# A change to a kernel

A Trainium2 kernel in raw Bass. Each change is traced through the code before it is run; then its result is given, and at the end why.

## The inputs

From the reference program:

~~~python
D_MODEL = 1024
BATCH = 1
SEQ = 1024
DEPTH = 1
DEC_BATCH = 8
DEC_SEQ = 4
PAST_LEN = 256
PAGE_SIZE = 128
MIX_WIDTH = D_MODEL
M_HEADS = 4
M_HEAD_DIM = MIX_WIDTH // 2 // M_HEADS
M_WIDTH = M_HEADS * M_HEAD_DIM
M_CHUNK = 64
A_HEADS = 8
A_HEAD_DIM = (MIX_WIDTH - M_WIDTH) // A_HEADS
A_WIDTH = A_HEADS * A_HEAD_DIM
IDX_HEADS = 8
IDX_DIM = 64
TOPK_MAX = 256
Q_BLOCK = 128
ROPE_THETA = 500000.0
ROT_FRACTION = 4
D_FF = -(-8 * D_MODEL // (3 * 256)) * 256
ALPHA = (2 * DEPTH) ** 0.25
BETA = (8 * DEPTH) ** -0.25
LN_EPS = 1e-5
IN_SPLITS = (M_WIDTH, M_WIDTH, M_WIDTH, M_WIDTH, M_HEADS, M_HEADS,
             A_WIDTH, A_WIDTH, A_WIDTH,
             IDX_HEADS * IDX_DIM, IDX_DIM, IDX_HEADS)
IN_DIM = sum(IN_SPLITS)
kernel_name = "hymba_mlstm_dsa_deepnorm_step"
_drawn_inputs = setup_inputs
def setup_inputs(seed: int = 0) -> dict:
    key = jax.random.key(seed)
    ks = jax.random.split(key, 24)
    n_pages = PAST_LEN // PAGE_SIZE
    n_used = DEC_BATCH * n_pages
    n_pool = n_used + n_used // 4
    nrm = lambda k, shape, scale: jax.random.normal(k, shape, jnp.float32) * scale
    f_bias = jnp.linspace(3.0, 6.0, M_HEADS, dtype=jnp.float32)
    b_gate = jnp.concatenate([nrm(ks[10], (DEPTH, M_HEADS), 0.1),
                              f_bias[None, :] + nrm(ks[11], (DEPTH, M_HEADS), 0.1)], axis=-1)
    return {
        "x_prompt": nrm(ks[0], (BATCH, SEQ, D_MODEL), 1.0),
        "x_sample": nrm(ks[1], (DEC_BATCH, DEC_SEQ, D_MODEL), 1.0),
        "cache_k": nrm(ks[2], (DEPTH, n_pool, PAGE_SIZE, A_HEADS, A_HEAD_DIM), 1.0),
        "cache_v": nrm(ks[3], (DEPTH, n_pool, PAGE_SIZE, A_HEADS, A_HEAD_DIM), 1.0),
        "cache_kidx": nrm(ks[4], (DEPTH, n_pool, PAGE_SIZE, IDX_DIM), 1.0),
        "state_C": nrm(ks[5], (DEPTH, DEC_BATCH, M_HEADS, M_HEAD_DIM, M_HEAD_DIM), 0.1),
        "state_n": nrm(ks[6], (DEPTH, DEC_BATCH, M_HEADS, M_HEAD_DIM), 0.1),
        "state_m": nrm(ks[7], (DEPTH, DEC_BATCH, M_HEADS), 1.0),
        "page_table": jax.random.permutation(ks[8], n_pool)[:n_used].reshape(DEC_BATCH, n_pages).astype(jnp.int32),
        "w_in": nrm(ks[9], (DEPTH, D_MODEL, IN_DIM), D_MODEL ** -0.5),
        "b_gate": b_gate,
        "w_out": nrm(ks[12], (DEPTH, MIX_WIDTH, D_MODEL), MIX_WIDTH ** -0.5 * BETA),
        "ln1_g": 1.0 + nrm(ks[13], (DEPTH, D_MODEL), 0.05),
        "ln1_b": nrm(ks[14], (DEPTH, D_MODEL), 0.02),
        "w_gate": nrm(ks[15], (DEPTH, D_MODEL, D_FF), D_MODEL ** -0.5),
        "w_up": nrm(ks[16], (DEPTH, D_MODEL, D_FF), D_MODEL ** -0.5),
        "w_down": nrm(ks[17], (DEPTH, D_FF, D_MODEL), D_FF ** -0.5 * BETA),
        "ln2_g": 1.0 + nrm(ks[18], (DEPTH, D_MODEL), 0.05),
        "ln2_b": nrm(ks[19], (DEPTH, D_MODEL), 0.02),
    }
def setup_inputs(seed=0):
    import zlib
    import numpy as np
    out = dict(_drawn_inputs(seed))
    spreads = {}
    factors = {'ln1_b': 2.748, 'ln2_b': 2.846}
    for name, (base, spread) in spreads.items():
        noise = np.random.default_rng([zlib.crc32(name.encode()), seed]).standard_normal(out[name].shape)
        drawn = base * np.exp(spread * noise) if base else spread * noise
        out[name] = __import__('jax').numpy.asarray(drawn.astype(out[name].dtype))
    for name, factor in factors.items():
        out[name] = (out[name] * factor).astype(out[name].dtype)
    return out
~~~

## The kernel

This version passes the check below. Parts that the changes do not touch are left out, as marked.

~~~python
import concourse.bass as bass
from concourse import mybir
from contextlib import ExitStack
F32 = mybir.dt.float32
F32R = mybir.dt.float32r
BF16 = mybir.dt.bfloat16
U8 = mybir.dt.uint8
I32 = mybir.dt.int32
ALU = mybir.AluOpType
ACT = mybir.ActivationFunctionType
P = 128
D = 1024
KD = D // P
SEQ = 1024
NB, NT = 8, 4
SMP = NB * NT
T = SEQ + SMP
TILES = SEQ // P + 1
LAST = TILES - 1
CH = T // 3
MH = 4
AH, AD = 8, 64
AW = AH * AD
PAGES = 2
PAST = PAGES * P
SC_W = PAST + SMP
TOPK, TOPK_S = 256, (PAST + NT) // 4
# ... lines 28 to 35 left out
NSM = IDX_D + 2 * MH + AH
# ... lines 37 to 39 left out
FIRST_SPARSE = TOPK // P
def rows(i):
    return SMP if i == LAST else P
def build(nc, x_prompt, x_sample, cache_k, cache_v, cache_kidx, state_C, state_n, state_m, page_table,
# ... lines 44 to 47 left out
          mv_dram, iw_dram, fm_dram):
    ctx = ExitStack()
    with ctx:
# ... lines 51 to 57 left out
        def take(n, name="buffer"):
            word = -(-top[0] // 8) * 8
            top[0] = word + n
            assert top[0] <= ARENA, top[0]
# ... lines 62 to 64 left out
        expand = sq[0:SMP, 4:6, :]
        rope = take(TILES * 32, "rope").rearrange("p (i c n) -> p i c n", c=2, n=16)
        small = take(64 + SMP * 2, "small")
        wsel_mask = small[:, 0:64].rearrange("p (g n) -> p g n", g=2)
        new_mask, new_mask_t = small[0:SMP, 64:96], small[0:SMP, 96:128]
# ... lines 70 to 72 left out
        iw = take(TILES * AH, "index_weights").rearrange("p (i h) -> p i h", h=AH)
        wcol = take(2, "sample_index_weights")
        wsel = take(2 * SMP, "sample_index_select").rearrange("p (g n) -> p g n", g=2)
# ... lines 76 to 81 left out
        scd = take(SC_W, "sample_scores")
        qbd = take(NB * 4 * SMP, "sample_queries").rearrange("p (q b n) -> p q b n", q=4, b=NB)
# ... lines 84 to 99 left out
        widths = [(i + 1) * P for i in range(TILES - 1)]
        n_sparse = LAST - FIRST_SPARSE
        score_flat = take(sum(widths[FIRST_SPARSE:]), "scores")
        score_at = top[0] - sum(widths[FIRST_SPARSE:])
        score, at = {}, 0
        for i in range(FIRST_SPARSE, TILES - 1):
            score[i] = score_flat[:, at:at + widths[i]]
            at += widths[i]
# ... lines 108 to 110 left out
        ropet = take(AH // 2 * 32, "rope_products")
# ... lines 112 to 115 left out
        assert work0 + 16 * KD <= XS0
        xs1 = put("xT_split", XS0, 2 * KD * T, F32R).rearrange("p (s k t) -> p s k t", s=2, k=KD)
        wsplit = [put(f"w_split{u}", at, 2 * KD * HALF, F32R).rearrange("p (s k n) -> p s k n", s=2, k=KD)
                  for u, at in enumerate((mixT_at, mkT_at))]
        wraw = [put(f"w_unit{u}", at, KD * HALF).rearrange("p (k n) -> p k n", k=KD)
                for u, at in enumerate((kT_at + 2048, iqT_at))]
# ... lines 122 to 128 left out
        relu = kT_flat[:, 0:4 * 512].rearrange("p (s n) -> p s n", s=4)
        relud = relu[:, 0:2, 0:SC_W]
        level = put("level", work0 + 128, 8, I32)[:, 0:n_sparse]
        level_f = level.bitcast(F32)
        flip = put("flip", work0 + 136, 8, I32)[:, 0:n_sparse]
        count = put("count", work0 + 144, 8)[:, 0:n_sparse]
        equal = put("equal", work0 + 160, SEQ, BF16)
        chosen_flat, chosen, at = put("chosen", kiT_at, sum(widths[FIRST_SPARSE:]), U8), {}, 0
        for i in range(FIRST_SPARSE, LAST):
            chosen[i] = chosen_flat[:, at:at + widths[i]]
            at += widths[i]
        running = put("running", kiT_at, SEQ)
        top[0] = work0
        v_tm = take(TILES * AW, "v").rearrange("p (i n) -> p i n", n=AW)
        work1 = top[0]
        psum = ctx.enter_context(nc.psum_tensor("bank", [P, 8 * 512], F32))
        PS = [psum[:, 512 * i:512 * i + 512] for i in range(8)]
        square_in = sem("square_in")
        const_in = sem("const_in")
        x_in = [sem(f"x_in{s}") for s in range(3)]
        x_low = sem("x_low")
        w_in_s, w_hi, w_lo = sem("w_in"), sem("w_hi"), sem("w_lo")
        wsm_in, wsm_hi, wsm_lo = sem("wsm_in"), sem("wsm_hi"), sem("wsm_lo")
        fstored = [sem(f"fstored{s}") for s in range(FST)]
        kix_in, gates_in = sem("kix_in"), sem("gates_in")
        wcol_in = sem("wcol_in")
        filled, freed = sem("filled"), sem("freed")
        roped, rope_step = sem("roped"), sem("rope_step")
        stored = [sem(f"stored{s}") for s in range(STG)]
        scored = sem("scored")
        causal_done = sem("causal_done")
        topk_step, topk_turn = sem("topk_step"), sem("topk_turn")
# ... lines 161 to 177 stand in the diff
            if i >= 2:
# ... lines 179 to 189 stand in the diff
        pos = {job: n for n, job in enumerate(jobs)}
        fm_no = {job: n for n, job in enumerate(j for j in jobs if j[0] == "fm")}
        unit_end = {}
        for n, j in enumerate(jobs):
            if j[0] == "tm" and j[1] != "ik":
                unit_end[unit_no[j[1], j[2]]] = n
            elif j[0] == "fm":
                unit_end[unit_no[j[1], j[2] // 2]] = n
        staged = [j for j in jobs if j[0] == "tm"]
        stage_no = {j: s for s, j in enumerate(staged)}
        rope_jobs = [j for j in staged if j[1] in ("iq", "ik", "ak", "aq")]
        rope_no = {j: r for r, j in enumerate(rope_jobs)}
        store_jobs = [j for j in staged if j[1] in ("ik", "ak", "av", "mv")]
        store_no, seen = {}, [0] * STG
        for j in store_jobs:
            seen[stage_no[j] % STG] += 1
            store_no[j] = seen[stage_no[j] % STG]
        idx_jobs = [j for j in jobs if j[0] == "idx"]
        idx_no = {j: r for r, j in enumerate(idx_jobs)}
        turned_into = dict(iq=iqT, ik=kiT, ak=kT, aq=qT)
        def tile_cols(i):
            return slice(i * P, i * P + rows(i))
        top[0] = work1
        masked = take(4 * SEQ, "attention_weights")
        probT = put("attention_weights_turned", iqT_at, 4 * SEQ).rearrange("p (s e j n) -> p s e j n", s=2, e=2, j=LAST)
        spread_inv = take(AW, "row_sums_spread")
        kraw_at = top[0]
        kraw = take(2 * PAGES * AW, "key_pages").rearrange("p (s j n) -> p s j n", s=2, j=PAGES)
        prob_s = take(2 * SC_W, "sample_weights").rearrange("p (g n) -> p g n", g=2)
        probT_s = take(2 * 3 * P, "sample_weights_turned").rearrange("p (g j n) -> p g j n", g=2, j=3)
        soft = take(8, "sample_softmax").rearrange("p (g n) -> p g n", g=2)
        lows = take(16, "row_minima").rearrange("p (s e c) -> p s e c", s=4, e=2)
        rowsum = take(2 * AH, "row_sums").rearrange("p (s h) -> p s h", s=2)
        rinv = take(2 * AH, "row_sums_inverted").rearrange("p (s h) -> p s h", s=2)
# ... lines 224 to 228 left out
        kT_new = put("kT_new", stage_at + 1568, 4 * SMP).rearrange("p (q n) -> p q n", q=4)
        dense01 = stage_flat[:, 0:3 * P]
        PAIRS = AH // 2
# ... lines 232 to 234 left out
        WIDE = sum(widths[i] > 512 for i, p in steps2)
        chunks = [-(-widths[i] // 512) for i, p in steps2]
# ... lines 237 to 246 left out
        def weights_slot(n, e):
            at = 2048 * (n % 2) + 1024 * e if n < WIDE else 1024 * (n % 4) + 512 * e
            return masked[:, at:at + (1024 if n < WIDE else 512)]
# ... lines 250 to 262 left out
        def pe_attention(pe):
            pe.wait_ge(freed, len(jobs))
            def scores(n):
                i, p = steps2[n]
                for c in range(chunks[n]):
# ... lines 268 to 270 left out
                    wd = min(512, widths[i] - 512 * c)
# ... lines 272 to 275 left out
            def turn(n):
# ... lines 277 to 285 left out
                if p == PAIRS - 1:
# ... lines 287 to 289 left out
                    for h in range(AH):
# ... lines 291 to 295 left out
            def free_turn_bank(t):
                if t >= 3 and turned_by_act(t - 3):
                    pe.wait_ge(att_left, act_turns(t - 3 + 1))
                elif t >= 3:
                    pe.wait_ge(att_right, t - 2 - act_turns(t - 2))
            def values(n):
# ... lines 302 to 304 left out
                done = turns_before[n] + len(turns[n])
                pe.wait_ge(att_left, act_turns(done))
                pe.wait_ge(att_right, done - act_turns(done))
# ... lines 308 to 326 left out
        def dve_attention(dve):
# ... lines 328 to 335 left out
            def mask(n):
# ... lines 337 to 341 left out
                for c in range(chunks[n]):
                    wd = min(512, widths[i] - 512 * c)
# ... lines 344 to 400 left out
        def act_attention(act):
            def weigh(n):
                i, p = steps2[n]
                o = order[i]
                for e in range(2):
# ... lines 406 to 409 left out
                    x = weights_slot(n, e)[:, 0:widths[i]]
# ... lines 411 to 440 left out
        def sp_attention(sp):
            sp.wait_ge(filled, len(jobs))
# ... lines 443 to 462 left out
        def load_page(sp, cache, b, j, dst, done):
            page = sp.value_load(ptab[0:1, b * PAGES + j:b * PAGES + j + 1], min_val=0, max_val=cache.shape[1] - 1)
            sp.dma_start(dst, cache[0, bass.ds(page, 1)].rearrange("a p h n -> (a p) (h n)")).then_inc(done, 16)
# ... lines 466 to 473 left out
        def sp_samples(sp):
            for b in (3, 2, 1, 0):
                i = min(i for i in score if sum(widths[FIRST_SPARSE:i + 1]) > b * PAGES * AW)
# ... lines 477 to 487 left out
        def pe_samples(pe):
# ... lines 489 to 510 left out
            def turn(g):
# ... lines 512 to 516 left out
                pe.transpose(PS[3][0:SMP, PAGES * P:3 * P], prob_s[:, g, PAST:SC_W], ident).then_inc(smp_turned, 1)
            def values(g):
# ... lines 519 to 526 left out
                pe.matmul(o, probT_s[0:SMP, g, 2, :], v_tm[0:SMP, LAST, :], start=False, stop=True, skip_group_check=True)\
# ... lines 528 to 542 left out
            for g in range(2):
                pe.matmul(PS[4 + g][:, 0:SC_W], expand[:, g, :], scd[0:SMP, :], start=True, stop=False, skip_group_check=True)
# ... lines 545 to 557 left out
        def act_samples(act):
# ... lines 559 to 569 left out
            def put_turned(g):
                act.wait_ge(smp_turned, g + 1)
                act.activation(probT_s[:, g, 0:2, :], PS[3][:, 0:2 * P].rearrange("p (j n) -> p j n", j=2), ACT.Copy)
                act.activation(probT_s[0:SMP, g, 2, :], PS[3][0:SMP, 2 * P:3 * P], ACT.Copy).then_inc(smp_put, 1)
# ... lines 574 to 588 left out
        def dve_samples(dve):
# ... lines 590 to 605 left out
            def take(g):
                dve.wait_ge(smp_oT, g + 1)
                for e in range(2):
                    lo, at = 64 * e, 3 * 512 + NT * e
                    src = psum[lo:lo + 64, at:at + 4 * (P + 2 * NT)].rearrange("p (q x) -> p q x", x=P + 2 * NT)[:, :, 0:P]\
                        .rearrange("p q (b y) -> p q b y", y=SMP)[:, :, :, 0:NT]
                    c = dve.tensor_copy(qT[lo:lo + 64, :, SEQ + 16 * g:SEQ + 16 * g + 16]
                                        .rearrange("p q (b t) -> p q b t", t=NT), src)
# ... lines 614 to 631 left out
        assert top[0] <= ARENA, top[0]
        assert scd_at + MH * 2 * VE <= gates_at
# ... lines 634 to 640 left out
        gls = take(MH * SMP, "state_decay_sample").rearrange("p (h t) -> p h t", h=MH)
        den = take(2 * 3 * MH, "denominator").rearrange("p (s r b e) -> p s r b e", s=2, r=3, b=2)
        assert top[0] <= work1
# ... lines 644 to 649 left out
        assert top[0] <= sample_end
# ... lines 651 to 658 left out
        mq = mixT[:, 0:MH, :]
# ... lines 660 to 679 left out
        def sp_rows(sp):
            sp.wait_ge(row_step, 3 + NB)
            sp.dma_start(m_prompt[0, 0, :].rearrange("(h n) -> h n", n=1), m_row[:, SEQ - 1:SEQ]).then_inc(m_stored, 16)
            sp.dma_start(m_sample[0].rearrange("b h -> h b"),
                         m_row[:, SEQ:T].rearrange("h (b t) -> h b t", b=NB)[:, :, NT - 1],
                         allow_slow_non_contiguous=True).then_inc(m_stored, 16)
        def sp_mlstm_loads(sp):
# ... lines 687 to 689 left out
            for n, dst in enumerate((mkT, mq)):
# ... lines 691 to 710 left out
        def dve_rows(dve):
# ... lines 712 to 728 left out
            for b in range(NB):
                c = slice(SEQ + NT * b, SEQ + NT * b + NT)
# ... lines 731 to 743 left out
            dve.tensor_tensor(g_row[:, SEQ:T].rearrange("h (c t) -> h c t", t=NT),
                              b_row[:, SEQ:T].rearrange("h (c t) -> h c t", t=NT),
                              m_prev[0:MH, LAST:LAST + NB].unsqueeze(2).to_broadcast([MH, NB, NT]), ALU.add)\
# ... lines 747 to 755 left out
        def act_columns(act):
            act.wait_ge(a_turned, 1)
            act.wait_ge(c_in, 16 * MH)
            for src, dst, func, scale in ((0, acol, ACT.Copy, 1.0), (CK * MH, emcol, ACT.Exp, -1.0)):
                act.activation(dst[:, 0:LAST, :], PS[3][:, src:src + LAST * MH].rearrange("p (c h) -> p c h", h=MH),
                               func, scale=scale)
                act.activation(dst[0:SMP, LAST, :], PS[3][0:SMP, src + LAST * MH:src + CK * MH], func, scale=scale)
# ... lines 763 to 777 left out
        def pe_mlstm(pe):
            def spread(n, part, h, j):
                if n >= SPREADS:
# ... lines 781 to 783 left out
                    elif h:
                        pe.wait_ge(cn_done, NB * h)
                elif n == SPREADS - 1:
# ... lines 787 to 789 left out
            def spread_samples():
                for part in range(2):
                    for h in range(MH):
                        mm = pe.matmul(PS[7][:, (MH * part + h) * SMP:(MH * part + h + 1) * SMP], head_row[:, h, :],
                                       (b_full, g_full)[part][:, SEQ:T], start=True, stop=True, skip_group_check=True)
                mm.then_inc(spread_ps, 1)
            def scores(n):
# ... lines 797 to 802 left out
                for h in range(MH):
                    mm = pe.matmul(PS[0][0:r, h * P:h * P + r], mkT[:, h, tile_cols(c)], mq[:, h, tile_cols(c)],
# ... lines 805 to 824 left out
            def sample_updates(h, j):
# ... lines 826 to 829 left out
                elif j == 1:
# ... lines 831 to 836 left out
            def outputs(n, e):
# ... lines 838 to 846 left out
                for i in range(2):
# ... lines 848 to 851 left out
                    if c == LAST:
                        for b in range(NB):
                            mm = pe.matmul(o, qblk[:, h, SMP * b:SMP * b + SMP], cn[:, h, b, :], start=False,
                                           stop=(b == NB - 1), skip_group_check=True)
                    elif c:
# ... lines 857 to 913 left out
        def act_mlstm(act):
# ... lines 915 to 922 left out
            def keys(n):
                c = ORD[n]
                act.wait_ge(k_ps, n + 1)
                if c == LAST:
                    act.wait_ge(ones_set, 4)
                    e = act.activation(kts[0:SMP, :, :], PS[1][0:SMP, :].rearrange("p (h n) -> p h n", h=MH), ACT.Copy)
# ... lines 929 to 964 left out
        def pool_mlstm(pool):
            pool.wait_ge(filled, len(jobs))
# ... lines 967 to 975 left out
            for h in range(MH):
                if h >= 2:
                    pool.wait_ge(us_ps, len(US) * (h - 1))
                w = wt[0:SMP, h, SEQ:T].rearrange("p (b t) -> p b t", t=NT)[:, :, NT - 1]
                pool.tensor_tensor(vblk[0:SMP, h % 2], mvx[0:SMP, LAST, h, :].unsqueeze(1).to_broadcast([SMP, NB, VE]),
                                   w.unsqueeze(2).to_broadcast([SMP, NB, VE]), ALU.mult).then_inc(vblk_done, 1)
        def dve_mlstm(dve):
# ... lines 983 to 987 left out
            def take_decays(n, h, j):
                dve.wait_ge(spread_ps, n + 1)
                dve.tensor_copy(gl[:, h, 4 * j:4 * j + 4], spread_bank(n).rearrange("p (c t) -> p c t", t=P)[:, :, P - 1])
                dve.tensor_tensor(qg[:, h, 512 * j:512 * j + 512], spread_bank(n), mq[:, h, 512 * j:512 * j + 512], ALU.mult)\
                    .then_inc(spread_taken, 1)
            def take_samples():
# ... lines 994 to 996 left out
                b = PS[7][0:SMP, 0:MH * SMP].rearrange("p (h t) -> p h t", h=MH)
                dve.tensor_tensor(wt[0:SMP, :, SEQ:T], b, new_mask_t.unsqueeze(1).to_broadcast([SMP, MH, SMP]), ALU.add)
                g = PS[7][:, MH * SMP:2 * MH * SMP].rearrange("p (h t) -> p h t", h=MH)
                for h in range(MH):
                    q = qblk[:, h, :].rearrange("p (b n) -> p b n", n=SMP + NT)[:, :, 0:NT]
                    dve.tensor_tensor(q, g[:, h, :].rearrange("p (b t) -> p b t", t=NT),
                                      mq[:, h, SEQ:T].rearrange("p (b t) -> p b t", t=NT), ALU.mult)
# ... lines 1004 to 1028 left out
            def carry_samples(h, j):
# ... lines 1030 to 1032 left out
                for b in range(lo, hi):
                    t = NT * b + NT - 1
# ... lines 1035 to 1053 left out
            def gate(n):
# ... lines 1055 to 1057 left out
                dve.tensor_tensor(mq[:, :, tile_cols(c)], PS[6].rearrange("p (h n) -> p h n", h=MH)[:, :, 0:r],
# ... lines 1059 to 1100 left out
        assert WD0 + 2 * D <= XS0 and GS1 >= 768 + KD * T and SILU0 + 3 * CH <= W0 and ST0 + 192 <= W0
        xs = put("x_split", XS0, 2 * KD * T, F32R).rearrange("p (s k t) -> p s k t", s=2, k=KD)
        gs = [put(f"gate_up_split{u}", at, 4 * KD * P, F32R).rearrange("p (s w k n) -> p s w k n", s=2, w=2, k=KD)
              for u, at in enumerate((GS0, GS1))]
# ... lines 1105 to 1117 left out
        wo = [put(f"out_weight_split{h}", at, 2 * KD * 512, F32R).rearrange("p (k s n) -> p k s n", k=KD, s=2)
              for h, at in enumerate((W0, W1))]
        wo_raw = [put(f"out_weight{h}", at, 2 * KD * 512).rearrange("p (k s n) -> p k s n", k=KD, s=2)[:, :, 1, :]
                  for h, at in enumerate((W0, W1))]
# ... lines 1122 to 1150 left out
        def sp_out(sp):
# ... lines 1152 to 1157 left out
            for dst, src in ((gain_col, ln1_g), (bias_col, ln1_b)):
                sp.dma_start(dst, src[0].rearrange("(k p) -> p k", p=P), allow_slow_non_contiguous=True)\
# ... lines 1160 to 1169 left out
        def pe_product(pe, h, i, between=None):
# ... lines 1171 to 1173 left out
            for k in range(KD):
# ... lines 1175 to 1181 left out
                if between and k == 3:
                    between()
# ... lines 1184 to 1198 left out
        def mix_low(eng, i, done):
            for j in range(2):
                k = slice(4 * j, 4 * j + 4)
                eng.wait_ge(mix_hi, 2 * i + j + 1)
                eng.tensor_tensor(mix(i, 1)[:, k, :], mixT[:, k, tile_cols(i)], mix(i, 0)[:, k, :].bitcast(F32), ALU.subtract)\
                    .then_inc(done, 1)
# ... lines 1205 to 1338 left out
        def pe_ffn(pe):
            def gate(g, u, first=False):
                pe.wait_ge(g_lo, g * 2 + (u + 2))
                for c in range(3):
# ... lines 1343 to 1347 left out
                    for w in range(2):
                        for k in range(KD):
# ... lines 1350 to 1354 left out
                            if ahead and k in (3, 7):
                                pe_x1(pe, ahead.pop(0))
# ... lines 1357 to 1431 left out
        def pool_ffn(pool):
            def low(g, u):
                pool.wait_ge(g_hi, g * 2 + (u + 1))
                pool.tensor_tensor(gs[u][:, 1], graw, gs[u][:, 0].bitcast(F32), ALU.subtract).then_inc(g_lo, 1)
# ... lines 1436 to 1439 left out
            low(0, 0)
            pool_x1(pool)
            with pool.Fori(0, GROUPS - 1) as g:
                low(g, 1)
                low(g + 1, 0)
                low_down(g)
            low(GROUPS - 1, 1)
# ... lines 1447 to 1587 left out
            pe_samples(pe)
            pe_columns(pe)
            pe.sem_inc(gu_ps, 6)
            pe.sem_inc(d_ps, 3 * MD)
            pe_mlstm(pe)
            pe_phase5(pe)
        def act_rest(act):
            act_attention(act)
            act_samples(act)
            act_columns(act)
            act_mlstm(act)
            act_phase5(act)
        def pool_rest(pool):
            pool_mlstm(pool)
            pool_phase5(pool)
        def dve_rest(dve):
            dve_rows(dve)
            dve_attention(dve)
            dve_samples(dve)
            dve_mlstm(dve)
            dve_phase5(dve)
        block = ctx.enter_context(nc.Block())
        @block.sync
        def _(sp):
            sp.dma_start(sq, c_square).then_inc(square_in, 16)
            def load_x(i):
                if i >= 3:
                    sp.wait_ge(filled, pos["xT", i - 3, 1] + 1)
                src = x_prompt[0, i * P:(i + 1) * P, :] if i < LAST else x_sample.rearrange("b t d -> (b t) d")
                sp.dma_start(xin[0:rows(i), i % 3, :], src).then_inc(x_in[i % 3], 16)
            win = w_in[0].rearrange("(k p) n -> p k n", p=P)
            def load_w(n):
                g, u = units[n]
# ... lines 1621 to 1627 stand in the diff
            load_w(0)
            load_x(3)
            sp.dma_start(rope, c_rope).then_inc(const_in, 16)
            sp.dma_start(small, c_small).then_inc(const_in, 16)
            sp.wait_ge(zeroed, 2)
            sp.dma_start(crow[0:MH, :], c_rows).then_inc(const_in, 16)
            sp.dma_start(m_prev[0:MH, LAST:LAST + NB], state_m[0].rearrange("b h -> h b"),
                         allow_slow_non_contiguous=True).then_inc(m_in, 16)
            sp.dma_start(ptab[:, :], page_table.rearrange("(a b) n -> a (b n)", a=1)).then_inc(const_in, 16)
            sp.dma_start(gate_b[IDX_D:IDX_D + 2 * MH, 0:1], b_gate[0, :].rearrange("(h n) -> h n", n=1)).then_inc(const_in, 16)
            for i in range(4, TILES):
                load_x(i)
            for lo, first, n in ((0, IK, IDX_D), (IDX_D, MI, 2 * MH), (IDX_D + 2 * MH, IK + IDX_D, AH)):
                sp.dma_start(wsm[:, :, lo:lo + n], win[:, :, first:first + n]).then_inc(wsm_in, 16)
            load_w(1)
            load_w(2)
            sp.wait_ge(const_in, 16 * 5)
            with sp.Fori(0, NB * PAGES) as j:
                page = sp.value_load(ptab[0:1, bass.ds(j, 1)], min_val=0, max_val=cache_kidx.shape[1] - 1)
                for twin in range(2):
                    sp.dma_start(kix_flat[:, bass.ds(j * P + twin * IDX_D, IDX_D)],
                                 cache_kidx[0, bass.ds(page, 1)].rearrange("a p n -> (a p) n")).then_inc(kix_in, 16)
            def store(g, u, i):
                j = ("tm", g, u, i)
                s = stage_no[j] % STG
                if g in ("ak", "ik"):
                    sp.wait_ge(roped, rope_no[j] + 1)
                else:
                    sp.wait_ge(freed, pos[j] + 1)
                smp, prm = dict(ak=(k_sample, k_prompt), av=(v_sample, v_prompt), ik=(kidx_sample, kidx_prompt),
                                mv=(None, None))[g]
                if g == "mv":
                    dst = mv_dram[i * P:i * P + rows(i), :]
                elif i == LAST:
                    dst = smp[0].rearrange("b t h n -> (b t) (h n)") if g != "ik" else smp[0].rearrange("b t n -> (b t) n")
                else:
                    dst = prm[0, 0, i * P:(i + 1) * P]
                    if g != "ik":
                        dst = dst.rearrange("t h n -> t (h n)")
                if g == "ik":
                    w = IDX_D
                else:
                    dst, w = dst[:, HALF * u:HALF * (u + 1)], HALF
                sp.dma_start(dst, stage[0:rows(i), s, 0:w]).then_inc(stored[s], 16)
            def store_all(g, u):
                for i in range(TILES):
                    store(g, u, i)
            load_w(3)
# ... lines 1676 to 1695 stand in the diff
                            sp.wait_ge(freed, pos["fm", g, m, c] + 1)
                            sp.dma_start(fm_dram[("mk", "mq", "mo").index(g), m, :, c * CH:(c + 1) * CH],
                                         fstage[:, f % FST, :]).then_inc(fstored[f % FST], 16)
            for s in range(STG):
                sp.wait_ge(stored[s], 16 * seen[s])
            for s in range(FST):
                sp.wait_ge(fstored[s], 16 * (len(fm_no) // FST))
            sp_rest(sp)
        @block.tensor
        def _(pe):
            pe.wait_ge(square_in, 16)
            for n, job in enumerate(jobs):
                kind = job[0]
                bank = PS[n % RING]
                if n >= RING:
                    pe.wait_ge(freed, n - RING + 1)
                    if jobs[n - RING][0] == "xT":
                        _, i, j = jobs[n - RING]
                        pe.wait_ge(x_low, 2 * i + j + 1)
                if kind == "xT":
                    _, i, j = job
                    r = rows(i)
                    if j == 0:
                        pe.wait_ge(x_in[i % 3], 16 * (i // 3 + 1))
                    for k in range(4):
                        mm = pe.transpose(bank[:, k * P:k * P + r], xin[0:r, i % 3, (4 * j + k) * P:(4 * j + k + 1) * P],
                                          ident[0:r, 0:r])
                elif kind == "tm":
                    _, g, u, i = job
                    if g == "ik":
                        pe.wait_ge(freed, pos["ikf", 2] + 1)
                        mm = pe.transpose(bank[0:rows(i), 0:NSM], kiT[0:NSM, tile_cols(i)], ident[0:NSM, 0:NSM])
                    else:
# ... lines 1729 to 1736 left out
                elif kind == "ikf":
# ... lines 1738 to 1744 left out
                elif kind == "tr":
                    _, g, u, i = job
                    r = rows(i)
                    pe.wait_ge(roped, rope_no["tm", g, u, i] + 1)
                    s = stage_no["tm", g, u, i] % STG
                    for k in range(1 if g == "ik" else 2):
                        mm = pe.transpose(bank[:, k * P:k * P + r], stage[0:r, s, k * P:(k + 1) * P], ident[0:r, 0:r])
                elif kind == "idx":
                    _, i, h, c = job
                    wd = min(512, widths[i] - 512 * c)
                    if h == 0 and c == 0:
                        pe.wait_ge(freed, pos["tr", "ik", 0, i] + 1)
# ... lines 1757 to 1759 left out
                elif kind == "kxT":
# ... lines 1761 to 1765 left out
                elif kind == "idxd":
                    _, g = job
                    pe.wait_ge(freed, pos["kxT", 3] + 1)
                    for b4 in range(4):
                        b = 4 * g + b4
                        o = bank[32 * b4:32 * b4 + 32]
                        for q in range(4):
                            mm = pe.matmul(o[:, 0:PAST], qbd[:, q, b, :],
                                           kixT[:, PAGES * b:PAGES * b + PAGES, :].rearrange("p j n -> p (j n)"),
                                           start=(q == 0), stop=(q == 3), tile_position=(0, 32 * b4))
                        for q in range(4):
                            mm = pe.matmul(o[:, PAST:SC_W], qbd[:, q, b, :], kiT[:, SEQ:T],
                                           start=(q == 0), stop=(q == 3), tile_position=(0, 32 * b4))
                elif kind == "scd":
                    pe.wait_ge(freed, pos["idxd", 1] + 1)
                    pe.wait_ge(wsel_done, 2)
                    for g in range(2):
                        mm = pe.matmul(bank[0:SMP, 0:SC_W], wsel[:, g, :], relud[:, g, :], start=(g == 0), stop=(g == 1))
                elif kind == "fm":
                    _, g, m, c = job
                    n_unit = unit_no[g, m // 2]
                    pe.wait_ge(w_lo, n_unit + 1)
                    for k in range(KD):
                        for a, b in PARTS:
                            mm = pe.matmul(bank[:, 0:CH], wsplit[n_unit % 2][:, a, k, (m % 2) * P:(m % 2 + 1) * P],
                                           xs1[:, b, k, c * CH:(c + 1) * CH],
                                           start=(k == 0 and (a, b) == PARTS[0]),
                                           stop=(k == KD - 1 and (a, b) == PARTS[-1]))
                mm.then_inc(filled, 1)
            pe_rest(pe)
        @block.scalar
        def _(act):
            def high(n):
                act.wait_ge(w_in_s, 16 * (n + 1))
                if n >= 2:
                    act.wait_ge(filled, unit_end[n - 2] + 1)
# ... lines 1802 to 1808 stand in the diff
                    if unit == 1:
                        act.wait_ge(wsm_in, 48)
                        act.activation(wsm_s[:, 0], wsm, ACT.Copy).then_inc(wsm_hi, 1)
                if job == ("fm", "mq", 2, 0):
                    act_forget(act)
                if job == ("fm", "mo", 1, 0):
                    act_decay(act)
                kind = job[0]
                bank = PS[n % RING]
                if kind == "tm":
                    _, g, u, i = job
                    s = stage_no[job]
                    if s >= STG:
                        last = staged[s - STG]
                        if last[1] in ("iq", "ik", "ak", "aq"):
                            act.wait_ge(filled, pos[("tr",) + last[1:]] + 1)
                        if last in store_no:
                            act.wait_ge(stored[s % STG], 16 * store_no[last])
                if kind == "idx" and idx_no[job] >= 4:
                    act.wait_ge(scored, idx_no[job] - 3)
                act.wait_ge(filled, n + 1)
                if kind == "xT":
                    _, i, j = job
                    out = act.activation(xs1[:, 0, 4 * j:4 * j + 4, tile_cols(i)],
                                         bank[:, :].rearrange("p (k n) -> p k n", k=4)[:, :, 0:rows(i)], ACT.Copy)
                elif kind == "tm":
                    _, g, u, i = job
                    r, st = rows(i), stage[:, stage_no[job] % STG, :]
                    if g == "ik":
                        act.activation(iw[0:r, i, :], bank[0:r, NSM - AH:NSM], ACT.Copy,
                                       scale=float(AH ** -0.5 * IDX_D ** -0.5))
                        act.activation(st[0:r, IDX_D:2 * IDX_D], bank[0:r, 0:IDX_D], ACT.Copy)
                        out = act.activation(st[0:r, 0:IDX_D], bank[0:r, 0:IDX_D], ACT.Copy)
                    else:
                        out = act.activation(st[0:r, :], bank[0:r, 0:HALF], ACT.Copy)
                elif kind == "ikf":
# ... lines 1845 to 1852 left out
                elif kind == "tr":
                    _, g, u, i = job
                    r = rows(i)
                    if g == "ik":
                        out = act.activation(kiT[:, tile_cols(i)], bank[:, 0:r], ACT.Copy)
                    else:
                        if g == "ak":
                            act.wait_ge(w_lo, 4)
                        if g == "aq" and i == 0:
                            act.wait_ge(filled, pos["idxd", 1] + 1)
                        if i == LAST and g in ("iq", "aq"):
                            act.wait_ge(zeroed, 1)
                            for h in range(4 * u, 4 * u + 4):
                                lo, k = 64 * (h % 2), h // 2 - 2 * u
                                act.activation(
                                    qbd[lo:lo + 64, h // 2, :, NT * h:NT * h + NT],
                                    bank[lo:lo + 64, k * P:k * P + SMP].rearrange("p (b t) -> p b t", b=NB), ACT.Copy)
                        out = act.activation(turned_into[g][:, 2 * u:2 * u + 2, tile_cols(i)],
                                             bank[:, 0:HALF].rearrange("p (k n) -> p k n", k=2)[:, :, 0:r], ACT.Copy,
                                             scale=-(AD ** -0.5) if g == "aq" else 1.0)
                elif kind == "idx":
                    _, i, h, c = job
                    wd = min(512, widths[i] - 512 * c)
                    out = act.activation(relu[:, idx_no[job] % 4, 0:wd], bank[:, 0:wd], ACT.Relu)
                elif kind == "kxT":
# ... lines 1878 to 1880 left out
                elif kind == "idxd":
                    if job[1] == 0:
                        act.wait_ge(scored, len(idx_jobs))
                    out = act.activation(relud[:, job[1], :], bank[:, 0:SC_W], ACT.Relu)
                elif kind == "scd":
                    out = act.activation(scd[0:SMP, :], bank[0:SMP, 0:SC_W], ACT.Copy)
                elif kind == "fm":
# ... lines 1888 to 1891 left out
                    out = act.activation(fstage[:, f % FST, :], bank[:, 0:CH],
                                         ACT.Sigmoid if g == "mo" else ACT.Copy,
                                         scale=float(P ** -0.5) if g == "mk" else 1.0)
# ... lines 1895 to 1897 left out
        def _(pool):
# ... lines 1899 to 1901 left out
            def rope_tile(job):
                nonlocal steps
                _, g, u, i = job
                r, hn = rows(i), 2 if g == "ik" else AH // 2
                s = stage[0:r, stage_no[job] % STG, 0:hn * AD].rearrange("p (h n) -> p h n", h=hn)
                t = ropet[0:r, 0:hn * 32].rearrange("p (h n) -> p h n", h=hn)
                cos = rope[0:r, i, 0, :].unsqueeze(1).to_broadcast([r, hn, 16])
                sin = rope[0:r, i, 1, :].unsqueeze(1).to_broadcast([r, hn, 16])
                pool.wait_ge(freed, pos[job] + 1)
                if steps:
                    pool.wait_ge(roped, steps)
                pool.tensor_tensor(t[:, :, 0:16], s[:, :, 0:16], cos, ALU.mult)
                pool.tensor_tensor(t[:, :, 16:24], s[:, :, 8:16], sin[:, :, 0:8], ALU.mult)
                pool.tensor_tensor(t[:, :, 24:32], s[:, :, 0:8], sin[:, :, 8:16], ALU.mult).then_inc(rope_step, 1)
                pool.wait_ge(rope_step, steps + 1)
                pool.tensor_tensor(s[:, :, 0:16], t[:, :, 0:16], t[:, :, 16:32], ALU.add).then_inc(roped, 1)
                steps += 1
            def low(n):
                pool.wait_ge(w_hi, n + 1)
                hi, lo = wsplit[n % 2][:, 0], wsplit[n % 2][:, 1]
                pool.tensor_tensor(lo, wraw[n >= 4], hi.bitcast(F32), ALU.subtract).then_inc(w_lo, 1)
            low(0)
            pool.memset(gates, 0.0).then_inc(zeroed, 1)
            pool.wait_ge(const_in, 16 * 5)
            for i in range(6):
                rope_tile(("tm", "iq", 0, i))
            low(1)
            pool.wait_ge(wsm_hi, 1)
            pool.tensor_tensor(wsm_s[:, 1], wsm, wsm_s[:, 0].bitcast(F32), ALU.subtract).then_inc(wsm_lo, 1)
            for job in rope_jobs[6:]:
                rope_tile(job)
                if job[3] == LAST and job[1] != "ik":
                    low(unit_no[job[1], job[2]] + 2)
                if job == ("tm", "ik", 0, LAST):
                    pool.wait_ge(wcol_in, 16 * (NB + 1))
# ... lines 1937 to 1942 stand in the diff
        @block.vector
        def _(dve):
            for n in range(2 * TILES):
                i, j = divmod(n, 2)
                job_no = pos["xT", i, j]
                dve.wait_ge(freed, job_no + 1)
                hi, lo = (xs1[:, s, 4 * j:4 * j + 4, tile_cols(i)] for s in range(2))
                dve.tensor_tensor(lo, PS[job_no % RING][:, :].rearrange("p (k n) -> p k n", k=4)[:, :, 0:rows(i)],
                                  hi.bitcast(F32), ALU.subtract).then_inc(x_low, 1)
            dve.wait_ge(square_in, 16)
            dve.wait_ge(const_in, 16 * 5)
            for job in idx_jobs:
                _, i, h, c = job
                r = idx_no[job]
                wd = min(512, widths[i] - 512 * c)
                cols = slice(512 * c, 512 * c + wd)
                dve.wait_ge(freed, pos[job] + 1)
                src = relu[:, r % 4, 0:wd]
                w = iw[:, i, h:h + 1]
                if h == 0:
                    dve.tensor_scalar(score[i][:, cols], src, w, None, ALU.mult).then_inc(scored, 1)
                else:
                    dve.wait_ge(scored, idx_no["idx", i, h - 1, c] + 1)
                    dve.scalar_tensor_tensor(out=score[i][:, cols], in0=src, scalar=w, in1=score[i][:, cols],
                                             op0=ALU.mult, op1=ALU.add).then_inc(scored, 1)
                if h == AH - 1 and 512 * c + wd == widths[i]:
                    dve.wait_ge(scored, r + 1)
                    diag = score[i][:, widths[i] - P:widths[i]]
                    dve.tensor_tensor(diag, diag, causal, ALU.add).then_inc(causal_done, 1)
            dve.wait_ge(causal_done, n_sparse)
            dve.wait_ge(freed, pos["scd",] + 1)
            sd, m8d = scd[0:SMP, :], m8[0:SMP, 24:32]
            dve.tensor_tensor(sd[:, PAST:SC_W], sd[:, PAST:SC_W], new_mask, ALU.add).then_inc(topk_step, 1)
# ... lines 1976 to 2018 left out
            for n, i in enumerate(sparse):
                w, x, same, run = widths[i], score[i], equal[:, 0:widths[i]], running[:, 0:widths[i]]
# ... lines 2021 to 2032 left out
            one_more = m8[0:SMP, 0:8]
# ... lines 2034 to 2045 left out
_OUTS = [(1, SEQ, D), (NB, NT, D), (1, 1, SEQ, AH, AD), (1, 1, SEQ, AH, AD), (1, 1, SEQ, IDX_D),
         (1, 1, MH, P, P), (1, 1, MH, P), (1, 1, MH),
         (1, NB, NT, AH, AD), (1, NB, NT, AH, AD), (1, NB, NT, IDX_D), (1, NB, MH, P, P), (1, NB, MH, P), (1, NB, MH)]
_SCRATCH = [(T, 512), (SMP, AH), (3, MH, P, T)]
def shape_constants():
# ... lines 2051 to 2058 left out
    bt = np.arange(SMP)
    for g in range(2):
        square[bt, 4 + g] = ((bt // NT)[:, None] == 4 * g + (r // 32)[None, :]) & ((bt % NT)[:, None] == (r % NT)[None, :])
    half = AD // 4 // 2
    pos = np.zeros((TILES, P), f)
    pos[:LAST] = np.arange(SEQ).reshape(LAST, P)
    pos[LAST] = PAST + r % NT
    inv = f(500000.0) ** (-(np.arange(half, dtype=f) / f(half)))
    ang = pos[:, :, None] * inv
    cos, sin = np.cos(ang), np.sin(ang)
    rope = np.stack([np.concatenate([cos, cos], -1), np.concatenate([-sin, sin], -1)], 2)
    small = np.zeros((P, 64 + 2 * SMP), f)
    small[:, 0:64] = square[0:SMP, 4:6].transpose(2, 1, 0).reshape(P, 64)
    own = ((bt // NT)[:, None] == (bt // NT)[None, :]) & (bt[None, :] <= bt[:, None])
    small[0:SMP, 64:96] = np.where(own, 0, NEG)
    small[0:SMP, 96:128] = np.where(own.T, 0, NEG)
    first = np.ones(T, f)
    first[0:SEQ:P] = 0
    first[SEQ:T:NT] = 0
# ... lines 2078 to 2080 left out
def kernel(**inputs):
# ... lines 2082 to 2089 left out
    for name, a in given:
        arrays[f"in_{name}_dram"] = a
        args.append(nc.dram_tensor(f"in_{name}_dram", a.shape, _mybir.dt.from_np(a.dtype), kind="ExternalInput").ap())
    for i, shape in enumerate(_OUTS):
        args.append(nc.dram_tensor(f"out_{i}_dram", shape, F32, kind="ExternalOutput").ap())
    for i, shape in enumerate(_SCRATCH):
        args.append(nc.dram_tensor(f"scratch_{i}_dram", shape, F32, kind="Internal").ap())
# ... lines 2097 to 2099 left out
~~~

## The check

Each version is built for the chip and then run in the instruction-level simulator with its race detector on. The run must end, and the outputs must be finite and agree with the reference within bounds. A version can fail by a data race, a semaphore race, a deadlock, NaN or inf, wrong values, a read of memory that it has not written, or a refusal by the build. The simulator fills memory that was never written with NaN and refuses most reads of bytes that still belong to an earlier tile.

## Change 1, to the kernel above

~~~diff
--- before.py
+++ after.py
@@ -161,17 +161,22 @@
         zeroed = sem("zeroed")
         wsel_done = sem("wsel_done")
         masks_done = sem("masks_done")
-        big = ["iq", "ak", "aq", "av", "mv", "mk", "mq", "mo"]
+        big = ["iq", "av", "ak", "aq", "mv", "mk", "mq", "mo"]
         col = dict(iq=IQ, ak=AK, aq=AQ, av=AV, mv=MV, mk=MK, mq=MQ, mo=MO)
         units = [(g, u) for g in big for u in range(2)]
         unit_no = {unit: n for n, unit in enumerate(units)}
+        late = []
         def tm_jobs(g, u, turned):
             out = []
             for i in range(TILES):
                 out.append(("tm", g, u, i))
-                if turned and i >= 2:
+                if late:
+                    out.append(late.pop(0))
+                elif turned and i >= 2:
                     out.append(("tr", g, u, i - 2))
-            return out + ([("tr", g, u, TILES - 2), ("tr", g, u, TILES - 1)] if turned else [])
+            done = sum(j[:3] == ("tr", g, u) for j in out)
+            late.extend([("tr", g, u, i) for i in range(done, TILES)] if turned else [])
+            return out
         jobs, first_unit = [], tm_jobs("iq", 0, True)
         for i in range(TILES):
             jobs += [("xT", i, 0), ("xT", i, 1)]
@@ -179,11 +184,23 @@
                 jobs += first_unit[:2]
                 first_unit = first_unit[2:]
         jobs += first_unit + tm_jobs("iq", 1, True)
-        jobs += [("ikf", c) for c in range(3)] + tm_jobs("ik", 0, True)
+        for c in range(3):
+            jobs += [("ikf", c)] + ([late.pop(0)] if late else [])
+        between = [("tm", "av", u, i) for u in range(2) for i in range(TILES)]
+        for job in tm_jobs("ik", 0, True):
+            jobs.append(job)
+            if job[0] == "tm":
+                jobs.append(between.pop(0))
         for i in range(FIRST_SPARSE, TILES - 1):
-            jobs += [("idx", i, h, c) for h in range(AH) for c in range(-(-widths[i] // 512))]
+            for h in range(0, AH, 2):
+                for c in range(-(-widths[i] // 512)):
+                    jobs += [("idx", i, h + e, c) for e in range(2)]
+                jobs += [late.pop(0)] if late else []
+                if between and (h == 2 or i >= 5 and h == 6):
+                    jobs.append(between.pop(0))
+        assert not between and not late
         jobs += [("kxT", q) for q in range(4)] + [("idxd", g) for g in range(2)] + [("scd",)]
-        for g in ("ak", "aq", "av", "mv"):
+        for g in ("ak", "aq", "mv"):
             jobs += tm_jobs(g, 0, g in ("ak", "aq")) + tm_jobs(g, 1, g in ("ak", "aq"))
         for g in ("mk", "mq", "mo"):
             jobs += [("fm", g, m, c) for m in range(4) for c in range(3)]
@@ -1621,7 +1638,7 @@
                 if n:
                     sp.wait_ge(w_lo, n)
                 if n == 4:
-                    sp.wait_ge(filled, pos["scd",] + 1)
+                    sp.wait_ge(filled, pos[idx_jobs[-1]] + 1)
                 sp.dma_start(wraw[n >= 4], win[:, :, col[g] + HALF * u:col[g] + HALF * (u + 1)]).then_inc(w_in_s, 16)
             for i in range(3):
                 load_x(i)
@@ -1676,20 +1693,26 @@
             sp.wait_ge(freed, pos["ikf", 2] + 1)
             for w in range(2):
                 sp.dma_start(gates[0:MH, w, :], gates[IDX_D + MH * w:IDX_D + MH * w + MH, 0, :]).then_inc(gates_in, 16)
-            store_all("ik", 0)
-            sp.dma_start(iw_dram, iw[0:SMP, LAST, :]).then_inc(wcol_in, 16)
-            sp.wait_ge(wcol_in, 16)
-            for b in range(NB):
-                sp.dma_start(wcol[32 * (b % 4):32 * (b % 4) + 32, b // 4:b // 4 + 1],
-                             iw_dram[NT * b:NT * b + NT, :].rearrange("t h -> h t"),
-                             allow_slow_non_contiguous=True).then_inc(wcol_in, 16)
+            for job in staged:
+                if job[1] in ("ik", "av"):
+                    store(*job[1:])
+                if job == ("tm", "ik", 0, LAST):
+                    sp.dma_start(iw_dram, iw[0:SMP, LAST, :]).then_inc(wcol_in, 16)
+                    sp.wait_ge(wcol_in, 16)
+                    for b in range(NB):
+                        sp.dma_start(wcol[32 * (b % 4):32 * (b % 4) + 32, b // 4:b // 4 + 1],
+                                     iw_dram[NT * b:NT * b + NT, :].rearrange("t h -> h t"),
+                                     allow_slow_non_contiguous=True).then_inc(wcol_in, 16)
             for n in range(2, len(units)):
                 g, u = units[n]
-                if 4 <= n + 2 < len(units):
+                if 6 <= n + 2 < len(units):
                     load_w(n + 2)
-                if g in ("ak", "av", "mv"):
+                if g in ("ak", "mv"):
                     store_all(g, u)
-                elif g != "aq":
+                if n == 3:
+                    load_w(4)
+                    load_w(5)
+                if g in ("mk", "mq", "mo"):
                     for m in range(2 * u, 2 * u + 2):
                         for c in range(3):
                             f = fm_no["fm", g, m, c]
@@ -1802,7 +1825,8 @@
                 act.activation(wsplit[n % 2][:, 0], wraw[n >= 4], ACT.Copy).then_inc(w_hi, 1)
             high_before = {6: [0], pos["tm", "iq", 0, 6]: [1]}
             for n in range(2, len(units)):
-                high_before.setdefault(unit_end[n - 2] + 1, []).append(n)
+                at = {4: pos["kxT", 0], 5: pos["tm", "ak", 0, 3]}.get(n, unit_end[n - 2] + 1)
+                high_before.setdefault(at, []).append(n)
             for n, job in enumerate(jobs):
                 for unit in high_before.get(n, ()):
                     high(unit)
@@ -1937,6 +1961,9 @@
                     for g in range(2):
                         pool.tensor_scalar(wsel[:, g, :], wsel_mask[:, g, :], wcol[:, g:g + 1], None, ALU.mult)\
                             .then_inc(wsel_done, 1)
+                    low(4)
+                if job == ("tm", "ak", 0, 4):
+                    low(5)
             for n in range(unit_no["aq", 1] + 3, len(units)):
                 low(n)
             pool_rest(pool)
~~~

### Trace

**Step 1. Hunks in order.**
1. `big`: units become iq0=0, iq1=1, av0=2, av1=3, ak0=4, ak1=5, aq0=6, aq1=7, mv0=8. `late` carries the last transposes of one unit into the next.
2. `jobs`: iq's late transposes go between `ikf`; av jobs go between ik and idx jobs; idx runs in head pairs. PSUM ring, `stage` slots, `pos`, `idx_no` move.
3. `load_w(4)` waits for the last idx instead of `scd` (buffer `wraw[1]` at `iqT_at`).
4. SP: ik and av stores follow `staged`; `load_w(4)` and `load_w(5)` come at n == 3.
5. ACT: `high(4)` at `kxT` 0, `high(5)` at ak0 tile 3.
6. Pool: `low(4)` after ik LAST, `low(5)` after ak0 tile 4.

**Step 2. Is each transpose emitted once, after its tile?** With TILES = 9, iq0 gives tm0, tm1, tm2, tr0, ..., tm8, tr6: 16 entries. `done` is 7, so late = tr7, tr8. The xT loop uses 14 entries for i = 2..8, and `jobs += first_unit` adds tm8, tr6. In iq1, i=0 and i=1 pop iq0's tr7 and tr8; i=2 finds `late` empty and emits its own tr0. `done` counts only `j[:3] == ("tr", g, u)`, again 7. iq1's tr7 and tr8 follow ikf 0 and 1. The same chain carries ak0, ak1, aq0, aq1; mv0 pops aq1's two, since `if late:` comes before the test of `turned`. Nothing is lost.

**Step 3. Does the assert hold?** `between` has 18 entries. ik takes nine (all of av0). For i = 2..7, h == 2 takes six, and i = 5, 6, 7 at h == 6 take three: nine. ik's tr7 and tr8 pop at i=2, h=0 and h=2. `assert not between and not late` passes.

**Step 4. Idx reordering.** For two chunks the order is (0,c0), (1,c0), (0,c1), (1,c1), (2,c0). Does DVE accumulate a head before its predecessor? Its wait is `idx_no["idx", i, h - 1, c] + 1`, always an earlier entry. The mask follows h=7 of the last chunk, which is the last job of i, behind `scored, r + 1`. Relu slot r % 4 is rewritten after `scored` reaches r-3, hence after job r-4 was read. PE's wait at (h=0, c=0) on `pos["tr", "ik", 0, i] + 1` also covers every iq transpose, as all precede it and `freed` counts in job order. For i=7, ik tr7 was popped during i=2. The matmul lines are left out; consecutive jobs take `PS[n % RING]`.

**Step 5. kiT under the interleave.** ik tm i reads columns i of `kiT`; tr i rewrites them later (two tiles later for i = 0 to 6), and ACT writes only after `filled` passes that later tr, which PE issues after the tm. The Trainium skill states that matmuls complete in program order, and a transpose is a matmul. The columns are safe.

**Step 6. Is the earlier load into iqT a race?** `wraw[1]` spans 8*256 = 2048 words from `iqT_at`. After the change it may be written while kxT, idxd and scd run. idxd reads `qbd`, `kixT` and `kiT`; scd reads `wsel` and `relud`, and `relud` is in kT. Could `kixT` lie in iqT? Its placement is left out. The line `if g == "aq" and i == 0:` with a wait on idxd 1 before writing `qT` points to an idxd operand in qT's bytes, which fits `kixT`, not iqT. The last readers of iqT are idx matmuls, closed by `sp.wait_ge(filled, pos[idx_jobs[-1]] + 1)`.

**Step 7. Weight chain.** `low` order on Pool: 0, 1, 2 (iq0 LAST), 3 (iq1 LAST), 4 (ik LAST), 5 (ak0 tile 4), 6 (ak0 LAST: 4+2), 7, 8, 9 (aq1 LAST), then from `unit_no["aq", 1] + 3` = 10. No gap, no repeat, so `w_lo` counts stay exact. SP loads 4, 5 at n == 3, then n+2 from 6 up. `high(4)` rewrites `wsplit[0]`, used by av0; its wait on `unit_end[2] + 1` closes that. `high(5)` rewrites `wsplit[1]` of av1, whose last tile follows the last idx. `load_w(5)` overwrites `wraw[1]` after `w_lo` 5, so both readers of unit 4 finished. Transposes of ak write kT over `wraw[0]`; `act.wait_ge(w_lo, 4)` now covers iq and av, exactly the four units held there.

**Step 8. Deadlock at kxT 0?** ACT stops there until `load_w(4)` lands. SP must first store av1 tile 8, whose `freed` is one job earlier, so it is met. `w_lo` 4 comes from iq1 LAST; the last idx is filled. Then `high(4)`, `low(4)`, `load_w(5)`, `high(5)` follow. Before that, `load_w(3)` precedes the stores, and av0 and av1 need only `low(2)` and `low(3)`.

**Step 9. Deadlock at ak0?** SP at n=4 calls `load_w(6)`, waiting for `w_lo` 6, before `store_all("ak", 0)`. `low(5)` comes after the rope of ak0 tile 4, so ACT must fill tiles 0 to 4 without any ak store. With five or more slots tile 4 reuses a slot of av1 or earlier, already stored. STG itself is left out; `kT_new` at `stage_at + 1568`, beyond six rows of 256 words, suggests seven or more, though it does not prove it. With four slots or fewer this would be a cycle. Tiles 5 onward need ak0 stores, which SP issues once `low(5)` is done.

**Step 10. Slot reuse in the ik/av mix.** Order: ik k, av k, tr k-2. At seven slots av k reuses ik k-3, whose tr is before ik k. At six, ik k reuses ik k-3, also past. At five, av k waits for the next job's tr, which PE can run in another bank. `store_no` counts by `staged` order and SP stores in the same order, so `stored` thresholds match. av1 tile 0 comes after ik tr8.

**Step 11. Sample weights.** `iw` LAST is copied out after `store("ik", 0, LAST)` waits on `roped`. Pool then waits for `wcol_in` of 16*9 before `wsel` and only then runs `low(4)`. SP has issued those loads before the av1 stores, so this wait is met.

**Step 12. The rest of SP.** n=5 waits `low(6)` (ak0 LAST), with ak0 already stored; n=8 waits `low(9)` after aq1 LAST; n=9 waits `low(10)`, whose `high` follows mv0's end, after mv0 was stored. All advance. `fm` stores keep their branch in the renamed test.

**Step 13. Weighing.** No fault follows from the printed lines. The riskiest new access is the earlier DMA of unit 4 over `iqT`, closed by the `filled` wait on the last idx. The residual risk is the unprinted STG and buffer placements. A pass is forecast.

Verdict before the run: it passes the check (chance of passing: 86 in 100).

### Result

The version passed the check.

## Why change 1 passed

A near version deadlocked:

~~~text
DeadlockException: Deadlock detected!
simulate(): machine quiescent with 10 timeline(s) still parked — deadlock:
  Core 0: PL waits for ACT, ACT waits for PE, PE waits for PL.
  The program has branches, so an instruction said to be still to come may never run.
  Core 0: PL is stuck at I-12034 (TensorTensor, kernel.py:1946): w_hi (Sem107) is 5 and must be >= 6. ACT I-10602 (Activation, kernel.py:1825) would add 1, but comes 3 instructions after I-10598, where ACT is stuck; 10 more instructions would add to it.
[cut]
~~~

From that version to this one:

~~~diff
--- before.py
+++ after.py
@@ -1963,4 +1963,5 @@
                             .then_inc(wsel_done, 1)
                     low(4)
+                if job == ("tm", "ak", 0, 4):
                     low(5)
             for n in range(unit_no["aq", 1] + 3, len(units)):
~~~

The place that the near version breaks is the split of unit 5 between ACT and Pool. ACT runs `high(5)` just before `pos["tm", "ak", 0, 3]`. In `tm_jobs`, with `late` empty at ak0, the jobs run tm0, tm1, tm2, tr0, tm3, so `high(5)` stands behind the evacuation of ak0's tr0. PE issues that transpose only after `pe.wait_ge(roped, rope_no["tm", g, u, i] + 1)`: 27 earlier rope jobs (iq0, iq1, ik), hence `roped` 28, from Pool's rope of ak0 tile 0.

`if job == ("tm", "ak", 0, 4):` puts `low(5)` after that rope and those of tiles 1 to 4. Tile 0's rope lets PE and ACT reach `high(5)`, so `w_hi` 6 can come.

The near version lacks that line, so `low(5)` directly follows `low(4)` after ik's last tile, before any ak0 rope. Its message shows the cycle: Pool is stuck at a TensorTensor with `w_hi` 5, needing 6, after highs 0 to 4. ACT's I-10602 would add the increment but comes after I-10598, where ACT waits for PE, and PE waits for Pool. I-10598 is likely ACT's `filled` wait for tr0; the printed part names only the engines. The rule, a wait placed ahead of the work that enables it on an in-order engine, comes from code and message.

The trace in hindsight. The forecast was right. No step's conclusion is false here, but step 9's "Tiles 5 onward need ak0 stores" holds only at five slots; with more slots the first tile to need one comes later. The deciding place was only partly traced: step 8 says "`high(4)`, `low(4)`, `load_w(5)`, `high(5)` follow" without noting that `high(5)` sits behind ak0's tr0, which needs Pool's rope of tile 0. Step 9 notes that `low(5)` comes after tile 4's rope, but tests only stage slots, not this ACT, PE and Pool cycle.

Steps 6 and 9 rested on left-out placements and STG. The pass settles step 9's deadlock doubt for this build, and the simulator reported no race over `iqT` for step 6. Step 4's matmul lines stayed unseen. Nothing was run on the chip.

To carry over. When a change moves one half of a two-engine handoff in in-order job lists, list what each engine must finish before its half, and check that the consumer's wait does not stand ahead of work, such as the first rope, that the producer's engine needs through a third engine.
